# A change to a kernel

A Trainium2 kernel in Tile for eight cores. Each change is traced through the code before it is run; then its result is given, and at the end why.

## The inputs

From the reference program:

~~~python
D_MODEL = 1024
BATCH = 1
SEQ = 256
DEPTH = 1
DEC_BATCH = 1
DEC_SEQ = 512
PAST_LEN = 128
RET_HEADS = 8
RET_DK = 64
RET_DV = 64
RET_WIDTH = RET_HEADS * RET_DV
RET_CHUNK = 128
ROPE_BASE = 10000.0
HG_HEADS = 4
HG_DK = 128
HG_DV = 128
HG_KDIM = HG_HEADS * HG_DK
HG_WIDTH = HG_HEADS * HG_DV
HG_CHUNK = 64
HG_SUB = 8
D_FF = 2816
CONV_W = 3
EPS = 1e-6
IN_SPLITS = (RET_HEADS * RET_DK, RET_HEADS * RET_DK, RET_WIDTH, RET_WIDTH,
             HG_KDIM, HG_KDIM, HG_KDIM, HG_WIDTH, HG_WIDTH, D_MODEL, D_MODEL)
D_IN = 2 * RET_HEADS * RET_DK + 2 * RET_WIDTH + 3 * HG_KDIM + 2 * HG_WIDTH + 2 * D_MODEL
F32 = jnp.float32
kernel_name = "hybrid_retention_hgrn2_convffn_encoder"
_drawn_inputs = setup_float32
def setup_float32(seed: int = 0) -> dict:
    key = jax.random.key(0)
    ks = jax.random.split(key, 16)
    def dense(k, shape, fan_in):
        return jax.random.normal(k, shape, F32) * fan_in ** -0.5
    def gain(k, shape):
        return 1.0 + 0.02 * jax.random.normal(k, shape, F32)
    return {
        "x_prompt": jax.random.normal(ks[0], (BATCH, SEQ, D_MODEL), F32),
        "x_sample": jax.random.normal(ks[1], (DEC_BATCH, DEC_SEQ, D_MODEL), F32),
        "w_in": dense(ks[2], (DEPTH, D_MODEL, D_IN), D_MODEL),
        "lower_bounds": 0.1 * jax.random.normal(ks[3], (DEPTH + 1, 2, HG_KDIM), F32),
        "w_ret_norm": gain(ks[4], (DEPTH, RET_WIDTH)),
        "w_hg_norm": gain(ks[5], (DEPTH, HG_WIDTH)),
        "w_ret_up": dense(ks[6], (DEPTH, RET_WIDTH, D_MODEL), RET_WIDTH),
        "w_hg_up": dense(ks[7], (DEPTH, HG_WIDTH, D_MODEL), HG_WIDTH),
        "w_out": dense(ks[8], (DEPTH, D_MODEL, D_MODEL), D_MODEL),
        "norm_mix": gain(ks[9], (DEPTH, D_MODEL)),
        "norm_ffn": gain(ks[10], (DEPTH, D_MODEL)),
        "w_ffn_in": dense(ks[11], (DEPTH, D_MODEL, 2 * D_FF), D_MODEL),
        "conv_w": dense(ks[12], (DEPTH, CONV_W, D_FF), CONV_W),
        "conv_b": 0.01 * jax.random.normal(ks[13], (DEPTH, D_FF), F32),
        "w_ffn_down": dense(ks[14], (DEPTH, D_FF, D_MODEL), D_FF),
        "norm_final": gain(ks[15], (D_MODEL,)),
    }
def setup_float32(seed=0):
    import zlib
    import numpy as np
    out = dict(_drawn_inputs(seed))
    spreads = {}
    factors = {'lower_bounds': 8.0,
     'w_ret_norm': 28.754,
     'w_hg_norm': 27.09,
     'norm_mix': 3.305,
     'norm_ffn': 14.338,
     'conv_b': 39.736,
     'norm_final': 8.191}
    for name, (base, spread) in spreads.items():
        noise = np.random.default_rng([zlib.crc32(name.encode()), seed]).standard_normal(out[name].shape)
        drawn = base * np.exp(spread * noise) if base else spread * noise
        out[name] = jnp.asarray(drawn.astype(out[name].dtype))
    for name, factor in factors.items():
        out[name] = (out[name] * factor).astype(out[name].dtype)
    return out
def setup_inputs():
    return {k: jnp.asarray(v).astype(jnp.bfloat16) for k, v in setup_float32(0).items()}
~~~

## The kernel

This version passes the check below. Parts that the changes do not touch are left out, as marked.

~~~python
import ml_dtypes
import numpy as np
import concourse.bass as bass
from concourse import mybir
from concourse.replica_groups import get_cc_xor_peer_info
BF = mybir.dt.bfloat16
F32 = mybir.dt.float32
I32 = mybir.dt.int32
ALU = mybir.AluOpType
ACT = mybir.ActivationFunctionType
ALL = [list(range(8))]
EPS = 1e-6
RSQ = ACT.Abs_reciprocal_sqrt
EIGHT = ("core_a", "core_b", "hbm")
SMALL = (1, 2, 4, 8, 16, 32)
def input_shard_spec():
    return {
        "x_prompt": (None, EIGHT, None),
        "x_sample": (None, EIGHT, None),
        "lower_bounds": (None, None, EIGHT),
        "w_ret_norm": (None, EIGHT),
        "w_hg_norm": (None, EIGHT),
        "conv_w": (None, None, EIGHT),
        "conv_b": (None, EIGHT),
    }
def _tables():
# ... lines 27 to 30 left out
    pos_cos = np.tile(np.cos(ang), (4, 1))
    pos_sin = np.tile(np.sin(ang), (4, 1))
# ... lines 33 to 40 left out
    for blk in (0, 64):
        for m in range(32):
            perm[blk + m + 32, blk + m] = -1.0
            perm[blk + m, blk + m + 32] = 1.0
    ident = np.eye(128)
    place = np.zeros((128, 2, 128))
    for p in range(64):
# ... lines 48 to 77 left out
    masks = np.concatenate([masks, masks], axis=0)
    return trig.astype(bf), ident.astype(bf), mats.astype(bf), bsel.astype(bf), dec.astype(bf), masks
def kernel(tc, ins, outs):
    nc = tc.nc
# ... lines 82 to 88 left out
    V, S, G, PE, SP = nc.vector, nc.scalar, nc.gpsimd, nc.tensor, nc.sync
# ... lines 90 to 92 left out
    with ExitStack() as st:
        st.enter_context(tc.manual_schedule())
        cp = st.enter_context(tc.tile_pool(name="const", bufs=1))
        ps = st.enter_context(
            tc.tile_pool(name="ps", bufs=1, space=bass.MemoryType.PSUM)
        )
        BUFS = {"p0": 1, "p1": 1, "p2": 1, "p3": 1, "sm": 2, "fa": 1, "fb": 1}
        turn = {"fl": 0, "pj": 0}
        cycle = {"fl": ("fa", "fb"), "pj": ("p0", "p1", "p2", "p3")}
        def sm(name="sm", shape=(128, 512), dtype=F32, tag="sm"):
            if tag in cycle:
                turn[tag] += 1
                tag = cycle[tag][turn[tag] % len(cycle[tag])]
            return ps.tile(list(shape), dtype, name=name, tag=tag, bufs=BUFS[tag])
        def T(shape, dtype=BF, name=None, tag=None, bufs=1):
            if tag is None:
                return cp.tile(list(shape), dtype, name=name)
            return cp.tile(list(shape), dtype, name=name, tag=tag, bufs=bufs)
# ... lines 111 to 113 left out
        S.dma_start(out=xo[0:64, :], in_=ins["x_sample"][0])
        S.dma_start(out=xo[64:96, :], in_=ins["x_prompt"][0])
        pid = SP.partition_id()
        identt = T([128, 128], BF, "identt")
        SP.dma_start(out=identt[:], in_=ident_d[:, :])
        ident = identt[:]
        nm = T([128, 8], BF, "nm")
        SP.dma_start(out=nm[:], in_=ins["norm_mix"][0].rearrange("(k p) -> p k", p=128))
# ... lines 122 to 131 left out
        def col(off, n, mul):
            return w_in[:, :, bass.ds(pid * mul + off, n)]
# ... lines 134 to 150 left out
        def keep_warm(n, tag="sm"):
            p = sm("p_warm", tag=tag)
            for _ in range(n):
                PE.matmul(p[:], lhsT=dummy[:, 0:128], rhs=dummy[:], start=True, stop=True)
        def part_ms(ss, tag, prev=None):
            b = T([96, 1], F32, tag)
            if prev is None:
                V.tensor_scalar(b[:], ss, 1.0 / 1024, EPS, ALU.mult, ALU.add)
            else:
                V.scalar_tensor_tensor(b[:], ss, 1.0 / 1024, prev[:], ALU.mult, ALU.add)
            return b
        def row_rs(last, before, tag):
            rs = T([96, 1], F32, tag + "_rs")
            S.activation(rs[:], last, RSQ, bias=before[:], scale=1.0 / 1024)
            return rs
        def norm_transpose(halves_, rs, nw, dsts, tag, ptags=("sm", "sm")):
            diag = T([96, 96], BF, tag + "_diag", "diag")
            V.tensor_scalar(diag[:], ident[0:96, 0:96], rs[:], None, ALU.mult)
            pts = []
            for q in range(2):
# ... lines 171 to 178 left out
        AG = "R p k f -> S p k (R f)"
        A2A = "R p S f -> S p R f"
        class Exchange:
            def __init__(self, outs_):
                self.outs = outs_
                self.cm = tc.collective(replica_groups=ALL, shared_outs=[o[:] for o in outs_], sems=len(outs_))
                self.cc = self.cm.__enter__()
                self.inc = [None] * len(outs_)
            def gather(self, i, src, pat):
                self.inc[i] = self.cc.remote_dma_broadcast_einops(self.outs[i][:], src[:], remote_sem=self.cc.sems[i], repeat=pat)
            def scatter(self, i, src, pat):
                self.inc[i] = self.cc.remote_dma_broadcast_einops(self.outs[i][:], src[:], remote_sem=self.cc.sems[i], rearrange=pat)
            def wait(self, i):
                self.cc.wait_inc(self.cc.sems[i], self.inc[i], acquire=[self.outs[i][:]])
            def close(self):
                self.cm.__exit__(None, None, None)
        def gather_rows(srcs, dsts, sent=None, between=None):
            e = Exchange(dsts)
            for i in range(5):
                if sent and i == 4:
                    sent()
                e.gather(i, srcs[i], AG)
            for i in range(4):
                e.wait(i)
            if between:
                between()
            e.wait(4)
            e.close()
        src1 = [T([128, 2, 64], BF, f"hs{q}") for q in range(4)] + [T([128, 8, 32], BF, "hp")]
        HS = [T([128, 2, 512], BF, f"HS{q}", f"HS{q}") for q in range(4)]
        HP = T([128, 8, 256], BF, "HP", "HP")
# ... lines 210 to 254 left out
        def load_conv(t):
            n = 128 if t < 2 else 96
            SP.dma_start(out=cw[0:n, t, :], in_=ins["conv_w"][0][:, t * 128 : t * 128 + n].rearrange("w p -> p w"))
            SP.dma_start(out=cb[0:n, t : t + 1], in_=ins["conv_b"][:, t * 128 : t * 128 + n].rearrange("o p -> p o"))
        def load_up(i, q):
            SP.dma_start(out=w_up[:, 4 * i + 2 * q : 4 * i + 2 * q + 2, :], in_=ins[("w_ret_up", "w_hg_up")[i]][0].rearrange("(k p) c -> p k c", p=128)[:, 2 * q : 2 * q + 2])
# ... lines 261 to 269 left out
        def load_wo(q):
            SP.dma_start(out=w_o[:, 4 * q : 4 * q + 4, :], in_=ins["w_out"][0].rearrange("(k p) c -> p k c", p=128)[:, 4 * q : 4 * q + 4, :])
        def load_fu(q):
            SP.dma_start(out=w_fu[:, 4 * q : 4 * q + 4, 0:352], in_=w_ffn[:, 4 * q : 4 * q + 4, bass.ds(pid * 352, 352)])
        load_wo(0)
        load_fu(0)
        def proj_piece(p, w, c0, m, hs, q):
            for k in range(2):
                PE.matmul(p[0:m, 0:512], lhsT=w[:, 2 * q + k, c0 : c0 + m], rhs=hs[q][:, k, :], start=(q == 0 and k == 0), stop=(q == 3 and k == 1))
        def proj_s(p, w, c0, m, hs, q):
            proj_piece(p, w, c0, m, hs, 2 * q)
            proj_piece(p, w, c0, m, hs, 2 * q + 1)
        def proj_p(p, w, c0, m, hp):
            for k in range(8):
                PE.matmul(p[0:m, 0:256], lhsT=w[:, k, c0 : c0 + m], rhs=hp[:, k, :], start=(k == 0), stop=(k == 7))
        def proj(w, c0, m, hs, hp, name, tag="pj"):
            pS, pP = sm(name + "s", tag=tag), sm(name + "p", tag=tag)
            proj_s(pS, w, c0, m, hs, 0)
            proj_s(pS, w, c0, m, hs, 1)
            proj_p(pP, w, c0, m, hp)
            return pS, pP
        def proj2(ws, names, hs, hp):
            pS = [sm(n + "s", tag="pj") for n in names]
            pP = [sm(n + "p", tag="pj") for n in names]
            for qq in ((0,), (1,), (2, 3)):
                for p, (w, c0, m) in zip(pS, ws):
                    for q in qq:
                        proj_piece(p, w, c0, m, hs, q)
            for p, (w, c0, m) in zip(pP, ws):
                proj_p(p, w, c0, m, hp)
            return list(zip(pS, pP))
        SEG = ((0, 512, 64), (512, 256, 32))
        def rows(ap, f):
            return ap.rearrange("p (r f) -> p r f", f=f)
# ... lines 304 to 317 left out
        X = [T([128, 2, 768], BF, "XA", "XA"), T([128, 2, 768], BF, "XB", "XB")]
        Tf = {1: g, 2: T([128, 384], F32, "tf2")}
        Tx = {1: T([128, 2, 384, 1], BF, "tx1", "tx1", 2)}
        def key(e, i):
            r0, n, _ = SEG[i]
            if e is S:
                S.activation(Q0[64:128, r0 : r0 + n], sig[i][64:128, :], ACT.Identity, bias=oml[64:128, :], scale=noml[64:128, :])
            else:
                e.tensor_scalar(X[0][0:64, 1, r0 : r0 + n], sig[i][0:64, :], noml[0:64, :], oml[0:64, :], ALU.mult, ALU.add)
        def forget(e, i):
            r0, n, _ = SEG[i]
            e.tensor_scalar(g[0:64, r0 : r0 + n], sig[i][0:64, :], oml[0:64, :], low[0:64, :], ALU.mult, ALU.add)
            e.tensor_scalar(g[64:128, r0 + 1 : r0 + n], sig[i][64:128, 0 : n - 1], oml[64:128, :], low[64:128, :], ALU.mult, ALU.add)
        def query(i):
            r0, n, _ = SEG[i]
            V.tensor_tensor(Q0[0:64, r0 : r0 + n], p_q[i][0:64, 0:n], qs[i][0:64, :], ALU.mult)
            V.tensor_copy(X[0][64:128, 1, r0 : r0 + n], Q0[0:64, r0 : r0 + n])
        def pairs(i):
            r0, n, _ = SEG[i]
            gv = g[:, r0 : r0 + n].rearrange("p (b two) -> p two b", two=2)
            b0, b1 = r0 // 2, (r0 + n) // 2
            V.tensor_tensor(Tf[2][:, b0:b1], gv[:, 0], gv[:, 1], ALU.mult)
            G.tensor_copy(Tx[1][:, :, b0:b1, 0], gv)
        def first(i):
            r0, n, _ = SEG[i]
            V.tensor_tensor(X[0][:, 0, r0 : r0 + n], Q0[:, r0 : r0 + n], g[:, r0 : r0 + n], ALU.mult)
        S.activation(sig[0][:], p_f[0][:], ACT.Sigmoid)
        key(S, 0)
# ... lines 346 to 358 left out
        first(1)
        for i, (r0, n, _) in enumerate(SEG):
            S.copy(vT[64:128, r0 : r0 + n], p_q[i][64:128, 0:n])
        def total(s):
            Tf[s] = T([128, 768 // s], F32, f"tf{s}")
            tv = Tf[s // 2][:].rearrange("p (b two) -> p b two", two=2)
            V.tensor_tensor(Tf[s][:], tv[:, :, 0], tv[:, :, 1], ALU.mult)
        def spread(s):
            nb = 384 // s
            Tx[s] = T([128, 2, nb, s], BF, f"tx{s % 3}", f"tx{s % 3}", 2)
            tb = Tf[s][:, 0:1]
            G.tensor_copy(Tx[s][:], bass.AP(tb.tensor, tb.offset, [tb.ap[0], [1, 2], [2, nb], [0, s]]))
        spread(2)
        C64 = T([128, 6, 64], BF, "C64")
        A = T([128, 3328], BF, "A", "A")
        def diag_ap(p0, p1, c0, n):
            base = A[p0:p1, c0 : c0 + 1]
            return bass.AP(base.tensor, base.offset, [base.ap[0], [640, 6], [1, n]])
        def ablk(t):
            return 512 * t if t < 4 else 640 * t - 128 * (t - 4)
        def halves(x, s, changed):
            b = x[:, 0, 0:1]
            nb = 768 // (2 * s)
            if changed:
                return bass.AP(b.tensor, b.offset + s, [b.ap[0], [768 - s, 2], [2 * s, nb], [1, s]])
            return bass.AP(b.tensor, b.offset, [b.ap[0], [768 + s, 2], [2 * s, nb], [1, s]])
        def level_matmuls(x, s):
            pf = sm("plf", (128, 256), F32, "pj")[:, 0:192].rearrange("p (t i) -> p t i", t=6)
            pb = sm("plb", (128, 256), F32, "pj")[:, 0:192].rearrange("p (t i) -> p t i", t=6)
            for t in range(6):
                for hf in range(2):
                    c = t * 128 + hf * 64
                    o = slice(hf * 64, hf * 64 + 64)
                    def part(a, slot, par):
                        return x[a : a + 64, slot, c : c + 64].rearrange("p (b two i) -> p b two i", two=2, i=s)[:, :, par, :]
                    PE.matmul(pf[o, t, :].rearrange("p (b i) -> p b i", i=s), lhsT=x[0:64, 1, c : c + 64], rhs=part(0, 0, 1), start=True, stop=True)
                    PE.matmul(pb[o, t, :].rearrange("p (b i) -> p b i", i=s), lhsT=x[64:128, 0, c : c + 64], rhs=part(64, 1, 0), start=True, stop=True)
            return pf, pb
        def keep_scores(pp, s, par):
            mi = SMALL.index(s) + (0 if par else 6)
            V.copy_predicated(
                C64[:].rearrange("p t (b two i) -> p t b two i", two=2, i=s)[:, :, :, par, :],
                masks[:, mi : mi + 1, :].to_broadcast([128, 6, 32]).rearrange("p t (b i) -> p t b i", i=s),
                pp.rearrange("p t (b i) -> p t b i", i=s),
            )
        vb = T([128, 6, 128], BF, "vb")
        vr = T([128, 6, 64], BF, "vr")
        def values(u):
            pv = sm("pv", (128, 2, 128), F32)
            for q in range(2):
                t = 2 * u + q
                for k in range(8):
                    lh = HS[k // 2][:, k % 2, t * 128 : (t + 1) * 128] if t < 4 else HP[:, k, (t - 4) * 128 : (t - 3) * 128]
                    PE.matmul(pv[:, q, :], lhsT=lh, rhs=w_v[:, k, :], start=(k == 0), stop=(k == 7))
            S.copy(vb[:, 2 * u : 2 * u + 2, :], pv[:])
        def ret_values():
            pv = sm("pvr", (128, 6, 64), F32)
            for t in range(6):
                PE.matmul(pv[:, t, :], lhsT=vT[64:128, t * 128 : (t + 1) * 128], rhs=ident[64:128, 64:128], start=True, stop=True)
            S.copy(vr[:], pv[:])
        GT = T([128, 8, 96], BF, "GT")
        gwf = T([128, 1], F32, "gwf")
        pgw = T([128, 768], BF, "pgw", "w_v")
        def gate_out(p, gsig):
            G.tensor_copy(gwf[:], gw[:])
            for i, (r0, n, f) in enumerate(SEG):
                f0 = 0 if i == 0 else 64
                S.activation(pgw[:, r0 : r0 + n], p[i][:, 0:n], ACT.Copy, scale=gwf[:])
                G.tensor_tensor(GT[:, :, f0 : f0 + f], rows(pgw[:, r0 : r0 + n], f), rows(gsig[i][:], f), ALU.mult)
        AR = T([128, 2560], BF, "AR", "AR")
        kT = T([64, 768], BF, "kT")
        qT = T([64, 768], BF, "qT")
        def scores(t):
            w = 512 if t < 4 else 256
            q0 = 0 if t < 4 else 512
            jt = t if t < 4 else t - 4
            c0 = t * 512 if t < 4 else 2048 + (t - 4) * 256
            pc = sm("pc")
            PE.matmul(pc[:, 0:w], lhsT=kT[:, t * 128 : (t + 1) * 128], rhs=qT[:, q0 : q0 + w], start=True, stop=True)
            V.tensor_tensor(AR[:, c0 : c0 + w], pc[:, 0:w], dec[:, 384 - 128 * jt : 384 - 128 * jt + w], ALU.mult)
        def filler():
            qS, qP = sm("p_qks", tag="fl"), sm("p_qkp", tag="fl")
            qk = T([128, 768], BF, "qk")
            r1 = T([128, 768], BF, "r1")
            r2 = T([128, 768], BF, "r2")
            proj_s(qS, w_qk, 0, 128, HS, 0)
# ... lines 445 to 458 left out
            proj_p(pP, w_rg, 0, 128, HP)
            V.tensor_tensor(r1[:], qk[:], trig[:, 0, :], ALU.mult)
            yield
            prs = [sm("p_rot") for _ in SEG]
            for pr, (r0, n, _) in zip(prs, SEG):
                PE.matmul(pr[:, 0:n], lhsT=perm, rhs=r2[:, r0 : r0 + n], start=True, stop=False)
                PE.matmul(pr[:, 0:n], lhsT=ident, rhs=r1[:, r0 : r0 + n], start=False, stop=True)
            yield
            for pr, (r0, n, _) in zip(prs, SEG):
                S.copy(kT[:, r0 : r0 + n], pr[64:128, 0:n])
                V.tensor_copy(qT[:, r0 : r0 + n], pr[0:64, 0:n])
            S.activation(gsig[0][:], pS[:], ACT.Sigmoid)
            S.activation(gsig[1][:], pP[:, 0:256], ACT.Sigmoid)
# ... lines 472 to 475 left out
        RO = T([128, 8, 96], BF, "RO")
        ROr = T([128, 8, 96], BF, "ROr")
        OB = T([128, 8, 96], BF, "OB")
        OBr = T([128, 8, 96], BF, "OBr")
        GG = [T([128, 8, 96], BF, f"GG{i}") for i in range(2)]
# ... lines 481 to 493 left out
        for s in SMALL:
# ... lines 495 to 497 left out
            if prev:
                keep_scores(prev[1], prev[0], 1)
            V.tensor_copy(halves(xn, s, False), halves(x, s, False))
            if prev:
                keep_scores(prev[2], prev[0], 0)
# ... lines 503 to 519 left out
        V.tensor_tensor(halves(xn, 64, True), halves(x, 64, True), Tx[64][:], ALU.mult)
        V.tensor_copy(halves(xn, 64, False), halves(x, 64, False))
        pl = sm("pl", (128, 6, 64), F32)
        for t in range(6):
# ... lines 524 to 528 left out
        x, xn = xn, x
        V.tensor_scalar(xn[:, 0, 384:512], x[:, 0, 384:512], Tf[128][:, 2:3], None, ALU.mult)
        V.tensor_scalar(xn[:, 1, 0:128], x[:, 1, 0:128], Tf[128][:, 1:2], None, ALU.mult)
        V.tensor_copy(xn[:, 0, 256:384], x[:, 0, 256:384])
        V.tensor_copy(xn[:, 1, 128:256], x[:, 1, 128:256])
        pbs = [sm("p128", tag="pj") for _ in range(2)]
        for t in range(6):
            dst = pbs[t % 2][:, 128 * (t // 2) : 128 * (t // 2) + 128]
            if t % 2 == 0:
                PE.matmul(dst, lhsT=x[0:64, 1, t * 128 : (t + 1) * 128], rhs=x[0:64, 0, (t + 1) * 128 : (t + 2) * 128], start=True, stop=True)
            else:
                PE.matmul(dst, lhsT=x[64:128, 0, t * 128 : (t + 1) * 128], rhs=x[64:128, 1, (t - 1) * 128 : t * 128], start=True, stop=True)
        next(fill)
        pcs = [sm("p256", tag="pj") for _ in range(2)]
        for t in range(4):
            dst = pcs[t // 2][:, (t % 2) * 256 : (t % 2 + 1) * 256]
            if t < 2:
                PE.matmul(dst, lhsT=xn[0:64, 1, t * 128 : (t + 1) * 128], rhs=xn[0:64, 0, 256:512], start=True, stop=True)
            else:
                PE.matmul(dst, lhsT=xn[64:128, 0, t * 128 : (t + 1) * 128], rhs=xn[64:128, 1, 0:256], start=True, stop=True)
        next(fill)
        ab = A[:, 0:1]
        for q in range(2):
            V.tensor_copy(
                bass.AP(ab.tensor, ab.offset + 128 + 384 * q, [ab.ap[0], [1280, 3], [1, 128]]),
                pbs[q][:, 0:384].rearrange("p (u i) -> p u i", u=3),
            )
        for w in range(2):
            (V.tensor_copy, S.copy)[w](
                bass.AP(ab.tensor, ab.offset + 256 + 768 * w, [ab.ap[0], [512, 2], [1, 256]]),
                pcs[w][:].rearrange("p (q i) -> p q i", q=2),
            )
        next(fill)
        pS, pP = sm("p_hgs", tag="pj"), sm("p_hgp", tag="pj")
        for t in range(4):
            PE.matmul(pS[:], lhsT=vb[:, t, :], rhs=A[:, ablk(t) : ablk(t) + 512], start=(t == 0), stop=(t == 3))
        S.copy(OB[:, :, 0:64], rows(pS[:], 64))
        for t in range(4, 6):
            PE.matmul(pP[:, 0:256], lhsT=vb[:, t, :], rhs=A[:, ablk(t) : ablk(t) + 256], start=(t == 4), stop=(t == 5))
        V.tensor_copy(OB[:, :, 64:96], rows(pP[:, 0:256], 32))
        e1.scatter(1, OB, A2A)
        def load_fv(q):
            SP.dma_start(out=w_fv[:, 4 * q : 4 * q + 4], in_=w_ffn[:, 4 * q : 4 * q + 4, bass.ds(pid * 352 + 2816, 320)])
        G.tensor_copy(w_fu[0:1, 4, 0:1], OB[0:1, 0, 0:1])
        load_fu(1)
        def merge_gate_out(i, j, p):
            _, n, f = SEG[j]
            S.activation(GG[i][:, :, 64 * j : 64 * j + f], rows(p[:, 0:n], f), ACT.Sigmoid)
        ga = sm("p_gas", tag="pj"), sm("p_gap", tag="pj")
        scores(0)
        scores(1)
        proj_s(ga[0], w_ga, 0, 128, HS, 0)
        scores(2)
        scores(3)
        proj_s(ga[0], w_ga, 0, 128, HS, 1)
        merge_gate_out(0, 0, ga[0])
        scores(4)
        scores(5)
        pS, pP = sm("p_rets", tag="pj"), sm("p_retp", tag="pj")
        for j in range(2):
            for q in range(2):
                t = 2 * j + q
                PE.matmul(pS[64 * q : 64 * q + 64, :], lhsT=vr[:, t, :], rhs=AR[:, t * 512 : (t + 1) * 512], start=(j == 0), stop=(j == 1))
        S.copy(RO[:, :, 0:64], rows(pS[:], 64))
        for q in range(2):
            PE.matmul(pP[64 * q : 64 * q + 64, 0:256], lhsT=vr[:, 4 + q, :], rhs=AR[:, 2048 + q * 256 : 2048 + (q + 1) * 256], start=True, stop=True)
        S.copy(RO[:, :, 64:96], rows(pP[:, 0:256], 32))
        e1.scatter(2, RO, A2A)
        G.tensor_copy(w_o[0:1, 4, 0:1], RO[0:1, 0, 0:1])
        load_wo(1)
        load_fv(0)
        load_fv(1)
        proj_p(ga[1], w_ga, 0, 128, HP)
        merge_gate_out(0, 1, ga[1])
        e1.scatter(3, GG[0], A2A)
        gb = sm("p_gbs", tag="fa"), sm("p_gbp", tag="fb")
        e1.wait(0)
        e1.wait(1)
        e1.wait(2)
        def gather_heads(src, at, name, tag):
            pp = sm(name, (128, 4, 96), F32, tag)
            for hf in range(2):
                a, lh = (slice(0, 128), fold[0]) if at is None else (slice(at, at + 64), ident[at : at + 64, at : at + 64])
                PE.matmul(pp[64 * hf : 64 * hf + 64], lhsT=lh, rhs=src[a, hf::2, :], start=True, stop=True)
            return pp
        osum = T([128, 4, 96], F32, "osum")
        V.tensor_tensor(osum[:], OBr[:, 0::2, :], OBr[:, 1::2, :], ALU.add)
        osq = [T([128, 4, 96], BF, f"osq{i}") for i in range(2)]
        S.activation(osq[1][:], osum[:], ACT.Square)
        pgr = gather_heads(GTr, 0, "pgr", "sm")
        pgh = gather_heads(GTr, 64, "pgh", "pj")
        rgate = T([128, 4, 96], BF, "rgate")
        V.tensor_copy(rgate[:], pgr[:])
        ppr = gather_heads(ROr, None, "ppr", "sm")
        S.activation(osq[0][:], ppr[:], ACT.Square)
        S.activation(warm[:], warm[:], RSQ)
        org = T([128, 4, 96], F32, "org")
        V.tensor_tensor(org[:], ppr[:], rgate[:], ALU.mult)
        ohg = T([128, 4, 96], F32, "ohg")
        V.tensor_tensor(ohg[:], osum[:], pgh[:], ALU.mult)
        proj_s(gb[0], w_gb, 0, 128, HS, 0)
        pss = sm("pss", (128, 256), F32, "pj")
        for k in range(8):
            PE.matmul(pss[0:12, 0:96], lhsT=sel[:, k, :], rhs=osq[k // 4][:, k % 4, :], start=(k == 0), stop=(k == 7))
        irms = T([12, 96], BF, "irms")
        S.activation(irms[:], pss[0:12, 0:96], RSQ, bias=epsc[0:12, :])
        proj_s(gb[0], w_gb, 0, 128, HS, 1)
        merge_gate_out(1, 0, gb[0])
        def bcast_rms(i, tag):
            prb = sm("prb", tag=tag)
            for k in range(4):
                PE.matmul(prb[:, 96 * k : 96 * k + 96], lhsT=bsel[:, 4 * i + k, :], rhs=irms[:], start=True, stop=True)
            return prb
        ret_hg = [T([128, 4, 96], BF, n) for n in ("retT", "hgo")]
        for i, o in enumerate((org, ohg)):
            prb = bcast_rms(i, "sm")
            V.tensor_tensor(ret_hg[i][:].rearrange("p h f -> p (h f)"), o[:].rearrange("p h f -> p (h f)"), prb[:, 0:384], ALU.mult)
        proj_p(gb[1], w_gb, 0, 128, HP)
        merge_gate_out(1, 1, gb[1])
        e1.scatter(4, GG[1], A2A)
        G.tensor_copy(w_d[2][0:1, 0, 0:1], GG[1][0:1, 0, 0:1])
        SP.dma_start(out=w_d[2][0:96, 0:6], in_=wdv[256:352, 0:6])
        for q in range(2):
            SP.dma_start(out=w_d[2][96:128, 3 * q : 3 * q + 3], in_=wdv[256:352, 6 + q].rearrange("(j p) n -> p j n", p=32))
        SP.dma_start(out=w_fu[:, :, 352:384], in_=w_ffn[:, :, bass.ds(pid * 352 + 3136, 32)])
        S.activation(warm[:], warm[:], RSQ)
        for i in range(3, 5):
            e1.wait(i)
        e1.close()
        nff = T([128, 8], F32, "nff")
        G.tensor_copy(nff[:], nf[:])
        cwf = T([128, 3, 3], F32, "cwf")
        cbf = T([128, 3], F32, "cbf")
        for t in range(3):
            n = 128 if t < 2 else 96
            G.tensor_copy(cwf[0:n, t, :], cw[0:n, t, :])
            G.tensor_copy(cbf[0:n, t : t + 1], cb[0:n, t : t + 1])
        COLS = ((0, 512), (512, 256), (768, 256))
        ROWS = (slice(0, 64), slice(64, 96))
        pm = [[(0, 6, sm("p_mix", tag="sm")), (6, 2, sm("p_mix", tag="sm"))], [(0, 8, sm("p_mix", tag="fb"))]]
        mg = [[T([128, 4, f], BF, f"mg{s}_{q}") for q in range(2)] for s, (_, _, f) in enumerate(SEG)]
        m12 = [[T([128, 8, f], BF, f"m{i}_{s}") for s, (_, _, f) in enumerate(SEG)] for i in range(2)]
        def up(i, s, ms):
            w, f = (w_ru, w_hu)[i], SEG[s][2]
            pu = sm("p_u", tag="pj")
            for j, m in enumerate(ms):
                for k in range(4):
                    PE.matmul(pu[:, f * j : f * j + f], lhsT=w[:, k, m * 128 : m * 128 + 128], rhs=ret_hg[i][:, k, ROWS[s]], start=(k == 0), stop=(k == 3))
            mm = slice(ms[0], ms[-1] + 1)
            V.tensor_tensor(m12[i][s][:, mm, :], rows(pu[:, 0 : f * len(ms)], f), GGr[i][:, mm, ROWS[s]], ALU.mult)
            if i == 1:
                for q in range(ms[0] // 4, ms[-1] // 4 + 1):
                    V.tensor_tensor(mg[s][q][:], m12[0][s][:, 4 * q : 4 * q + 4, :], m12[1][s][:, 4 * q : 4 * q + 4, :], ALU.add)
        def own_x(s):
            f = SEG[s][2]
            for k0, nk, p in pm[s]:
                for k in range(nk):
                    c = 128 * (k0 + k)
                    PE.matmul(p[:, f * k : f * k + f], lhsT=xo[ROWS[s], c : c + 128], rhs=ident[ROWS[s], ROWS[s]], start=(k == 0), stop=False)
        def out_proj(s, q):
            f = SEG[s][2]
            for k0, nk, p in pm[s]:
                for k in range(nk):
                    c = 128 * (k0 + k)
                    for m in range(4 * q, 4 * q + 4):
                        PE.matmul(p[:, f * k : f * k + f], lhsT=w_o[:, m, c : c + 128], rhs=mg[s][q][:, m - 4 * q, :], start=False, stop=(k == nk - 1 and m == 7))
        up(0, 0, range(8))
        up(1, 0, range(4))
        up(1, 0, range(4, 8))
        up(0, 1, range(8))
        w_d[0] = T([128, 8, 1024], BF, "w_d0", "w16a")
        w_d[1] = T([128, 8, 1024], BF, "w_d1", "w16b")
        def load_wd(t, r0, r1, after=None):
            if after is not None:
                G.tensor_copy(w_d[t][0:1, r0, 0:1], after)
            SP.dma_start(out=w_d[t][:, r0:r1], in_=wdv[t * 128 : t * 128 + 128, r0:r1])
        own_x(0)
        out_proj(0, 0)
        out_proj(0, 1)
        xw = T([128, 8, 32], F32, "xw")
        sq2 = [T([128, 8, f], BF, f"n2_sq{s}") for s, (_, _, f) in enumerate(SEG)]
        rs2 = [T([128, f], F32, f"n2_rs{s}") for s, (_, _, f) in enumerate(SEG)]
        hb = T([128, 8, 96], BF, "hb", "w_qk")
        def squares(s):
            f = SEG[s][2]
            for k0, nk, p in pm[s]:
                S.activation(sq2[s][:, k0 : k0 + nk, :], rows(p[:, 0 : f * nk], f), ACT.Square)
                if s:
                    V.tensor_tensor(xw[:], rows(p[:, 0 : f * nk], f), nf[:].unsqueeze(2).to_broadcast([128, nk, f]), ALU.mult)
        def row_scale(s):
            f = SEG[s][2]
            pq = sm("p_sq", tag="fa")
            for k in range(8):
                PE.matmul(pq[:, 0:f], lhsT=mean[:], rhs=sq2[s][:, k, :], start=(k == 0), stop=(k == 7))
            S.activation(rs2[s][:], pq[:, 0:f], RSQ, bias=epsc[:])
        def keep_h(s):
            f = SEG[s][2]
            for k0, nk, p in pm[s]:
                S.copy(hb[:, k0 : k0 + nk, ROWS[s]], rows(p[:, 0 : f * nk], f))
        squares(0)
        up(1, 1, range(8))
        row_scale(0)
        own_x(1)
        out_proj(1, 0)
        src2 = [T([128, 2, 64], BF, f"hs2{q}") for q in range(4)] + [T([128, 8, 32], BF, "hp2")]
        py = [sm("p_y", tag=f"p{i}") for i in range(3)]
        def residual(w):
            for k in range(8):
                i = 0 if k < 4 else k // 2 - 1
                c = 128 * k - COLS[i][0]
                PE.matmul(py[i][0:96, c : c + 128], lhsT=w[:, k, :], rhs=ident, start=(c == 0), stop=False)
        for k in range(8):
            k0, _, p = pm[0][k // 6]
            V.scalar_tensor_tensor(src2[k // 2][:, k % 2, :], p[:, 64 * (k - k0) : 64 * (k - k0) + 64], nff[:, k : k + 1], rs2[0][:], ALU.mult, ALU.mult)
        keep_h(0)
        keep_warm(1, "fa")
        HS2 = [T([128, 2, 512], BF, f"HS2{q}", f"HS{q}") for q in range(4)]
        HP2 = T([128, 8, 256], BF, "HP2", "HP")
        e2 = Exchange(HS2 + [HP2])
        for i in range(4):
            e2.gather(i, src2[i], AG)
        load_wd(0, 0, 2, src2[3][0:1, 0, 0:1])
        for i in range(4):
            e2.wait(i)
        FN = (128, 128, 96)
        acr = [[T([128, 8, f], BF, f"acr{t}_{i}") for t in range(3)] for i, (_, _, f) in enumerate(SEG)]
        def pack(i):
            a = acr[i][2]
            for q in range(2):
                for j in range(3):
                    V.tensor_copy(a[96:128, 3 * q + j, :], a[32 * j : 32 * j + 32, 6 + q, :])
        def conv(t, i, p):
            n, w = FN[t], SEG[i][1]
            a = T([128, w], F32, f"a{t}_{i}", ("sig", "qs", "X")[t] + ("AB"[i] if t == 2 else str(i)))
            S.activation(a[0:n, :], p[0:n, 0:w], ACT.Identity, bias=cbf[0:n, t : t + 1], scale=cwf[0:n, t, 1:2])
            V.scalar_tensor_tensor(a[0:n, 1:w], p[0:n, 0 : w - 1], cwf[0:n, t, 0:1], a[0:n, 1:w], ALU.mult, ALU.add)
            V.scalar_tensor_tensor(a[0:n, 0 : w - 1], p[0:n, 1:w], cwf[0:n, t, 2:3], a[0:n, 0 : w - 1], ALU.mult, ALU.add)
            return a
        def gelu(t, i, a):
            n, w = FN[t], SEG[i][1]
            o = T([128, w], BF, f"ge{t}_{i}")
            S.activation(o[0:n, :], a[0:n, :], ACT.Gelu_apprx_tanh)
            return o
        def mult_v(t, i, o, p):
            w, f = SEG[i][1:]
            ac = T([FN[t], 8, f], BF, f"ac{t}_{i}")
            if t < 2:
                V.tensor_tensor(ac[:], rows(o[:], f), rows(p[:, 0:w], f), ALU.mult)
            else:
                pc, pd = p
                V.tensor_tensor(ac[64:96], rows(o[64:96, :], f), rows(pc[96:128, 0:w], f), ALU.mult)
                for h in range(2):
                    V.tensor_tensor(ac[0:64, 4 * h : 4 * h + 4, :], rows(o[0:64, h * w // 2 : (h + 1) * w // 2], f), rows(pd[64 * h : 64 * h + 64, 0 : w // 2], f), ALU.mult)
            e3.scatter(3 * i + t, ac, A2A)
        def proj_last(p, i):
            w = SEG[i][1] // 2
            for k in range(8):
                x = HP2[:, k, :] if i else HS2[k // 2][:, k % 2, :]
                for h in range(2):
                    PE.matmul(p[64 * h : 64 * h + 64, 0:w], lhsT=w_fv[:, k, 256:320], rhs=x[:, h * w : (h + 1) * w], start=(k == 0), stop=(k == 7))
        pu = [sm("p_u", tag=n) for n in ("sm", "sm", "p3")]
        for q in range(4):
            for t in range(3):
                proj_piece(pu[t], w_fu, 128 * t, 128, HS2, q)
            if q == 0:
                out_proj(1, 1)
                squares(1)
            if q == 1:
                row_scale(1)
                V.tensor_tensor(src2[4][:], xw[:], rs2[1][:].unsqueeze(1).to_broadcast([128, 8, 32]), ALU.mult)
                keep_h(1)
                S.activation(warm[:], warm[:], ACT.Gelu_apprx_tanh)
                e2.gather(4, src2[4], AG)
                for t, r0, r1 in ((0, 2, 5), (0, 5, 8), (1, 0, 4), (1, 4, 8)):
                    load_wd(t, r0, r1, HS2[3][0:1, 0, 0:1])
                e2.wait(4)
                e2.close()
            if q == 2:
                residual(hb)
        e3 = Exchange([acr[i][t][0 : FN[t]] for i in range(2) for t in range(3)])
        pv = []
        for t in range(2):
            pv.append(sm("p_v", tag=("fb", "fa")[t]))
            for q in range(2):
                proj_s(pv[t], w_fv, 128 * t, 128, HS2, q)
        a = [conv(0, 0, pu[0]), conv(1, 0, pu[1])]
        o = [gelu(0, 0, a[0])]
        a.append(conv(2, 0, pu[2]))
        o += [gelu(1, 0, a[1]), gelu(2, 0, a[2])]
        pv.append(sm("p_v", tag="sm"))
        proj_last(pv[2], 0)
        mult_v(0, 0, o[0], pv[0])
        mult_v(1, 0, o[1], pv[1])
        mult_v(2, 0, o[2], (pu[2], pv[2]))
        a, o = [], []
        for t in range(3):
            pu[t] = sm("p_u", tag=("sm", "fb", "fa")[t])
            proj_p(pu[t], w_fu, 128 * t, 128, HP2)
            a.append(conv(t, 1, pu[t]))
            if t:
                o.append(gelu(t - 1, 1, a[t - 1]))
        o.append(gelu(2, 1, a[2]))
        for t in range(2):
            pv[t] = sm("p_v", tag=("p3", "sm")[t])
            proj_p(pv[t], w_fv, 128 * t, 128, HP2)
            mult_v(t, 1, o[t], pv[t])
        pv[2] = sm("p_v", tag="sm")
        proj_last(pv[2], 1)
        mult_v(2, 1, o[2], (pu[2], pv[2]))
        S.activation(warm[:], warm[:], RSQ)
        for j in range(6):
            e3.wait(j)
            if j % 3 == 2:
                pack(j // 3)
        e3.close()
        finS = T([128, 4, 1024], BF, "finS", "A")
        finP = T([128, 2, 1024], BF, "finP", "HP")
        KT = [(t, r) for t in range(3) for r in range((8, 8, 6)[t])]
        class Tail:
            def __init__(self, i):
                self.i, self.f = i, SEG[i][2]
                f = self.f
                self.o = slice(64 * i, 64 * i + f)
                self.sb = [T([128, n], BF, f"dn{i}_{c}") for c, (_, n) in enumerate(COLS)]
                self.z = T([128, 1024], BF, f"z{i}", ("trig", "w_v")[i])
                self.yo = T([128, 1024], BF, f"yo{i}", ("AR", "g")[i])
                self.ss = T([128, 3], F32, f"yss{i}")
                self.pd, self.ms = {}, None
            def down(self, c, lo=0, hi=11):
                c0, n = COLS[c]
                f, g = self.f, 128 // self.f
                if lo == 0:
                    self.pd[c] = sm("p_dn", tag=(("fb", "fa", "p3"), ("sm", "sm", "fb"))[self.i][c])
                def one(j, q, a, b, start, stop):
                    t, r = KT[j]
                    PE.matmul(
                        self.pd[c][f * q : f * q + f, a:b],
                        lhsT=acr[self.i][t][:, r, :],
                        rhs=w_d[t][:, r, c0 + a : c0 + b],
                        start=start,
                        stop=stop,
                    )
                if self.i == 0:
                    for j in range(lo, hi):
                        for q in range(2):
                            one(2 * j + q, q, 0, n, j == 0, j == 10)
                    return
                for j in range(lo, min(hi, 4)):
                    for q in range(4):
                        one(4 * j + q, q, 0, n, j == 0, False)
                if hi > 4:
                    half = [(q % 2 * n // 2, q % 2 * n // 2 + n // 2) for q in range(4)]
                    for q in range(4):
                        one(16 + q, q, *half[q], False, False)
                    for q in range(4):
                        one(16 + q, q, *half[q - 1], False, False)
                    for q in range(4):
                        one(20 + q // 2, q, *half[q], False, True)
            def evac(self, c, copy):
                c0, n = COLS[c]
                copy(self.sb[c][:, 0:n], self.pd[c][:, 0:n])
            def back(self, c):
                c0, n = COLS[c]
                PE.matmul(py[c][self.o, 0:n], lhsT=fold[self.i], rhs=self.sb[c][:, 0:n], start=False, stop=True)
            def square(self, c):
                c0, n = COLS[c]
                yj = T([128, n], BF, f"yj{self.i}_{c}", f"sq{c % 2}", 1)
                S.activation(yj[self.o, :], py[c][self.o, 0:n], ACT.Square, accum_out=self.ss[self.o, c : c + 1])
            def scaled(self, c):
                c0, n = COLS[c]
                V.tensor_tensor(self.z[self.o, c0 : c0 + n], py[c][self.o, 0:n], nfin[self.o, c0 : c0 + n], ALU.mult)
            def mean(self, c):
                b = T([128, 1], F32, f"yms{self.i}_{c}")
                if self.ms is None:
                    V.tensor_scalar(b[self.o, :], self.ss[self.o, c : c + 1], 1.0 / 1024, EPS, ALU.mult, ALU.add)
                else:
                    V.scalar_tensor_tensor(b[self.o, :], self.ss[self.o, c : c + 1], 1.0 / 1024, self.ms[self.o, :], ALU.mult, ALU.add)
                self.ms = b
            def finish(self):
                rs = T([128, 1], F32, f"yrs{self.i}")
                o = self.o
                S.activation(rs[o, :], self.ss[o, 2:3], RSQ, bias=self.ms[o, :], scale=1.0 / 1024)
                n = (1024, 832)[self.i]
                V.tensor_scalar(self.yo[o, 0:n], self.z[o, 0:n], rs[o, :], None, ALU.mult)
                if n < 1024:
                    S.activation(self.yo[o, n:1024], self.z[o, n:1024], ACT.Copy, scale=rs[o, :])
            def stats(self, c):
                self.square(c)
                self.scaled(c)
                if c < 2:
                    self.mean(c)
        ts, tp = Tail(0), Tail(1)
        ts.down(0)
        ts.evac(0, S.copy)
        ts.down(1)
        ts.evac(1, S.copy)
        ts.back(0)
        ts.stats(0)
        ts.down(2, 0, 7)
        ts.back(1)
        ts.down(2, 7)
        ts.evac(2, S.copy)
        ts.stats(1)
        tp.down(0, 0, 2)
        ts.back(2)
        tp.down(0, 2)
        ts.stats(2)
        ts.finish()
        tp.evac(0, S.copy)
        tp.down(1)
        tp.evac(1, V.tensor_copy)
        tp.back(0)
        tp.stats(0)
        tp.down(2, 0, 3)
        tp.back(1)
        tp.down(2, 3)
        tp.evac(2, S.copy)
        tp.stats(1)
        tp.back(2)
        tp.stats(2)
        tp.finish()
        out_s = outs[1][0].rearrange("(s p) n -> p s n", p=128)
        out_p = outs[0][0].rearrange("(s p) n -> p s n", p=128)
        with tc.collective(replica_groups=ALL, shared_outs=[finS[:], finP[:]], sems=4) as cc:
            for i, (tail, fin, per) in enumerate(((ts, finS, 2), (tp, finP, 4))):
                f, out = tail.f, (out_s, out_p)[i]
                with tc.If(pid == 0):
                    SP.dma_start(out=out[0:f, 0, :], in_=tail.yo[tail.o, :])
                for part in range(2):
                    for arm in tc.SwitchCoreId([mybir.EngineType.Pool], n=128):
                        rank = arm.logical % 8
                        if rank and rank // 4 == part:
                            to0 = get_cc_xor_peer_info(arm.logical, rank, node_id_4=arm.node_id_4)
                            p0 = rank % per * f
                            cc.remote_dma(
                                fin[p0 : p0 + f, rank // per, :],
                                tail.yo[tail.o, :],
                                remote_sem=cc.sems[2 * i + part],
                                pid=to0.peer_pid,
                                routing_id=to0.peer_routing_id,
                                dma_engine_mask=to0.peer_dma_mask,
                            )
                        elif rank == 0:
                            due = sum(
                                get_cc_xor_peer_info(arm.logical + r, r, node_id_4=arm.node_id_4).peer_dma_mask.bit_count()
                                for r in range(max(1, 4 * part), 4 * part + 4)
                            )
                            if i == 0 and part == 0:
                                cc.wait_entry_barrier(synchronizes=[])
                            half = fin[:, 4 // per * part : 4 // per * (part + 1), :]
                            cc.wait_inc(cc.sems[2 * i + part], due, acquire=[half])
                    with tc.If(pid == 0):
                        s0, s1 = 4 // per * part, 4 // per * (part + 1)
                        if part == 0:
                            SP.dma_start(out=out[f:128, 0, :], in_=fin[f:128, 0, :])
                            s0 = 1
                        if s1 > s0:
                            SP.dma_start(out=out[:, s0:s1, :], in_=fin[:, s0:s1, :])
~~~

## The check

Each version is built for the chip and then run in the instruction-level simulator with its race detector on. The run must end, and the outputs must be finite and agree with the reference within bounds. A version can fail by a data race, a semaphore race, a deadlock, NaN or inf, wrong values, a read of memory that it has not written, or a refusal by the build. The simulator fills memory that was never written with NaN and refuses most reads of bytes that still belong to an earlier tile. Tile gives a tile its slot at its first write; tiles of one tag take their slots in the order in which the code first writes them, while other ready work may be reordered; a deadlock over slots is found when the kernel is built.

## Change 1, to the kernel above

~~~diff
--- before.py
+++ after.py
@@ -726,21 +726,25 @@
             for k0, nk, p in pm[s]:
                 S.copy(hb[:, k0 : k0 + nk, ROWS[s]], rows(p[:, 0 : f * nk], f))
         squares(0)
+        keep_h(0)
         up(1, 1, range(8))
         row_scale(0)
         own_x(1)
-        out_proj(1, 0)
         src2 = [T([128, 2, 64], BF, f"hs2{q}") for q in range(4)] + [T([128, 8, 32], BF, "hp2")]
         py = [sm("p_y", tag=f"p{i}") for i in range(3)]
-        def residual(w):
+        def residual(s):
             for k in range(8):
                 i = 0 if k < 4 else k // 2 - 1
                 c = 128 * k - COLS[i][0]
-                PE.matmul(py[i][0:96, c : c + 128], lhsT=w[:, k, :], rhs=ident, start=(c == 0), stop=False)
+                PE.matmul(py[i][ROWS[s], c : c + 128], lhsT=hb[:, k, ROWS[s]], rhs=ident, start=(c == 0), stop=False)
+        residual(0)
+        out_proj(1, 0)
+        out_proj(1, 1)
         for k in range(8):
             k0, _, p = pm[0][k // 6]
             V.scalar_tensor_tensor(src2[k // 2][:, k % 2, :], p[:, 64 * (k - k0) : 64 * (k - k0) + 64], nff[:, k : k + 1], rs2[0][:], ALU.mult, ALU.mult)
-        keep_h(0)
+        squares(1)
+        keep_h(1)
         keep_warm(1, "fa")
         HS2 = [T([128, 2, 512], BF, f"HS2{q}", f"HS{q}") for q in range(4)]
         HP2 = T([128, 8, 256], BF, "HP2", "HP")
@@ -748,8 +752,6 @@
         for i in range(4):
             e2.gather(i, src2[i], AG)
         load_wd(0, 0, 2, src2[3][0:1, 0, 0:1])
-        for i in range(4):
-            e2.wait(i)
         FN = (128, 128, 96)
         acr = [[T([128, 8, f], BF, f"acr{t}_{i}") for t in range(3)] for i, (_, _, f) in enumerate(SEG)]
         def pack(i):
@@ -791,20 +793,18 @@
             for t in range(3):
                 proj_piece(pu[t], w_fu, 128 * t, 128, HS2, q)
             if q == 0:
-                out_proj(1, 1)
-                squares(1)
-            if q == 1:
                 row_scale(1)
                 V.tensor_tensor(src2[4][:], xw[:], rs2[1][:].unsqueeze(1).to_broadcast([128, 8, 32]), ALU.mult)
-                keep_h(1)
                 S.activation(warm[:], warm[:], ACT.Gelu_apprx_tanh)
                 e2.gather(4, src2[4], AG)
                 for t, r0, r1 in ((0, 2, 5), (0, 5, 8), (1, 0, 4), (1, 4, 8)):
-                    load_wd(t, r0, r1, HS2[3][0:1, 0, 0:1])
+                    load_wd(t, r0, r1, src2[4][0:1, 0, 0:1])
+                for i in range(4):
+                    e2.wait(i)
                 e2.wait(4)
                 e2.close()
             if q == 2:
-                residual(hb)
+                residual(1)
         e3 = Exchange([acr[i][t][0 : FN[t]] for i in range(2) for t in range(3)])
         pv = []
         for t in range(2):
~~~

### Trace

1. Hunks in the diff's order.
- `keep_h(0)` moves to just after `squares(0)`: ScalarE reads `pm[0]` (two `sm` banks) and writes `hb[:, :, 0:64]`.
- `residual` takes a segment `s` and writes `py[i][ROWS[s], ...]` (tags p0, p1, p2). `residual(0)` runs before `out_proj(1, 0)`.
- `out_proj(1, 1)`, `squares(1)` and `keep_h(1)` move ahead of the exchange; they touch `pm[1]` (tag fb), `xw`, `sq2[1]` and `hb[:, :, 64:96]`.
- The loop `for i in range(4): e2.wait(i)` after the gathers goes. It reappears inside `if q == 0`, after the `proj_piece` calls of that trip.
- `row_scale(1)`, the write of `src2[4]` and `e2.gather(4, ...)` move from q = 1 to q = 0.
- Four `load_wd` calls take `src2[4]` in place of `HS2[3]` as their `after`.
- `residual(hb)` at q = 2 becomes `residual(1)`.

2. Is `hb` written before it is read? `keep_h(0)` runs over `pm[0]`: (k0, nk) = (0, 6), then (6, 2), so k = 0..7 of columns 0:64 are filled from banks that `out_proj(0, 1)` finished. `residual(0)` reads `hb[:, k, 0:64]`, k = 0..7. `keep_h(1)` fills columns 64:96 from `(0, 8, fb)`, and `residual(1)` reads those. Every column has its producer first, under the same name.

3. Does splitting `residual` break the accumulation in `py`? k = 0: i = 0, c = 0, start True. k = 3: c = 384. k = 4: i = 1, c = 0, start True. k = 5: c = 128. k = 6: i = 2, c = 0. k = 7: c = 128. For s = 0 the outputs are partitions 0:64, quadrants 0 and 1; for s = 1, partitions 64:96, quadrant 2. The Trainium skill's PSUM page says that a first matmul clears bits only over the bank and the quadrants it writes. `residual(1)` with start at c = 0 therefore leaves the bits of quadrants 0 and 1 set. Later `back` writes `py[c][self.o]` with start False, onto 0:64 and 64:96. The operands are `hb` [128, 64] or [128, 32] against `ident` [128, 128], both bf16 in SBUF, so shapes agree. The sums stay whole.

4. Can the earlier first write of `py` hang on a slot? The previous owners of p0, p1 and p2 are `up` tiles from the pj cycle. The last, `up(1, 1, range(8))`, comes before, and its VectorE product depends on nothing later. No pj tile is requested after `py`; `pu[2]` uses p3 by name, as does the later `p_v`. No wait points backwards here.

5. Are the other banks free in turn? `row_scale(0)` uses fa, then `keep_warm(1, "fa")`, then `row_scale(1)` uses fa. Each earlier one is read by `rs2` or needs no reader. `pu[0]` and `pu[1]` take both `sm` slots from `pm[0]`, whose last readers are `keep_h(0)` and the `src2` loop, both already issued. `pm[1]` in fb is read by `squares(1)` and `keep_h(1)` before `pv[0]` takes fb. The slots close.

6. Is `pm[1]` complete before `squares(1)`? `own_x(1)` starts at k = 0, `out_proj(1, 0)` adds m = 0..3 and `out_proj(1, 1)` adds m = 4..7 with stop at k = 7. `mg[1][1]` comes from `up(1, 1, range(8))`, whose i = 1 branch runs q = 0 and 1. All of it precedes.

7. The new `after` operand: `G.tensor_copy(w_d[t][0:1, r0, 0:1], after)` reads `src2[4][0:1, 0, 0:1]`, a bf16 SBUF element that the `V.tensor_tensor` a few lines above wrote. GpSimd may read SBUF, and the copied byte pair is then overwritten by the weight load of the same row. Values are unaffected.

8. Now the moved waits. Before the change, the order was gathers 0..3, waits 0..3, then `proj_piece`. After it, the code order is:
- `e2 = Exchange(HS2 + [HP2])`, then `e2.gather(i, src2[i], AG)` for i = 0..3;
- `load_wd(0, 0, 2, ...)`;
- q = 0: `proj_piece(pu[t], w_fu, 128 * t, 128, HS2, 0)` for t = 0, 1, 2;
- only then `row_scale(1)`, gather 4, `e2.wait(0..3)`, `e2.wait(4)`, `e2.close()`.

9. What does the q = 0 trip read? `proj_piece` issues `rhs=hs[q][:, k, :]` with k = 0, 1, that is `HS2[0][:, 0, :]` and `HS2[0][:, 1, :]`, all 512 columns, for three t: six matmuls. Those 512 columns are eight ranks times 64, so seven eighths come from other cores.

10. Does any line before those reads order them after arrival? `Exchange.wait` is the one place with `wait_inc(self.cc.sems[i], self.inc[i], acquire=[self.outs[i][:]])`, and for i = 0 it is now issued after the matmuls. The gather calls start this core's own sends; finishing them says nothing of a peer's send into this core. The DMA page of the Trainium skill says data has landed only once the full increment has arrived. The dependencies of the matmuls (`w_fu`, the `sm` and p3 slots) concern local work. `load_wd(0, 0, 2, src2[3]...)` follows the local `src2` and is no fence for remote data either.

11. Could a remaining line close it by accident? For q = 1, 2 and 3, `HS2[1..3]` are read after the q = 0 block with waits 0..3, so those trips are ordered. In q = 0 the block comes after all three `proj_piece` calls. The acquire in `e2.wait(0)` orders later readers, not the six already issued. PE reads of `HS2[0]` and the peers' DMA writes of the same SBUF bytes are thus unordered on every core and every schedule.

12. What shows first? The slot of tag HS0 held `HS[0]`, the old normalised rows. An early read could get those bytes, which might be reported as another tile's data; it could also give wrong numbers. The underlying fault is that a remote write and a local read have nothing between them, which the race detector looks for whatever the arrival time.

13. Does the rest of e2 stay sound? Gather 4 on `sems[4]` has its own `inc`, and waits use one semaphore per index, so no semaphore is shared within e2. `wait(4)` depends on `row_scale(1)`, whose inputs exist before the exchange, so no cycle arises among the cores.

14. Weighing: the `py` split, bank turns and early `hb` all close. The certain fault is the six q = 0 matmuls over `HS2[0]` issued before `e2.wait(0)`. The forecast is a data race in SBUF between the peers' gather writes and the PE reads; a stale-tile read refusal is the next most likely form of the same fault.

Verdict before the run: it fails with a data race (chance of passing: 5 in 100).

### Result

The version failed with a data race.

~~~text
concourse.bass_interp.WorkerRaceCondition: Worker process crashed during simulation: 2 (exit code 1), 5 (exit code 1)
Worker 2 raised bass_rust.RaceCondition: Multi-core race on HS20_1238: prior op issued by core 1, current op issued by core 1 (detected on core 1)
READ(HS20_1238) without proper synchronization with prior op WRITE(HS20_1238) that updates collective_2_88 to 18, but this READ only waited on collective_2_88 >= 16.
Prior Instruction I-1245 :  PL RemoteDMABroadcastHostgenTriggerAnt wait:S[monotonic_255]>=R[Pool_monotonic_255_cnt] out=[dt.bfloat16@HS20_1238_set:[[1024, 128], [1, 1024]]] in=[dt.bfloat16@hs20_1145_set:[[128, 128], [1, 128]]] contiguous_bytes=128 remote_sem=103 remote_sem_name=collective_2_88 local_sem_update=SyncUpdate(sync_type='semaphore', id=122, ant_name='DMAHOSTGEN1_88', update_mode='sem-add-imm', update_value=16, update_reg=None) src_stride_d=0 src_stride_i=262144 src_stride_j=128 dst_stride_s=128 dst_stride_i=262144 dst_stride_j=1024 dim_i=128 dim_j=2 dst_shared=False cce=0 cce_dtype= [cut]
Current Instruction I-1260 :  PE Matmult wait:S[DVE_88]>=95 out=[dt.float32@p_u_1257_set:[[512, 128], [1, 512]]] in=[dt.bfloat16@HS20_1238_set:[[1024, 128], [1, 512]], dt.bfloat16@w_fu_231_set:[[3072, 128], [1, 128]]] start_tensor_calc=True stop_tensor_calc=False tile_size=(128, 128) tile_position=(0, 0) ldweights=False  layer=timed_kernel
Prior Instruction Traceback:
File "kernel.py", line 753, in kernel
e2.gather(i, src2[i], AG)
File "kernel.py", line 188, in gather
self.inc[i] = self.cc.remote_dma_broadcast_einops(self.outs[i][:], src[:], remote_sem=self.cc.sems[i], repeat=pat)
~~~

## Trying a fix

Steps 8 to 10 hold the fault. The message's WRITE, I-1245, is `e2.gather(0, ...)` into `HS20_1238`, taking `collective_2_88` to 18; the READ, I-1260, is a matmul of the q = 0 trip with `w_fu`, ordered only after 16, an earlier total. The repair declares waits 0 to 3 before the first `proj_piece`; wait 4 may stay, as `HP2` is read later.

~~~diff
--- before.py
+++ after.py
@@ -753,4 +753,6 @@
             e2.gather(i, src2[i], AG)
         load_wd(0, 0, 2, src2[3][0:1, 0, 0:1])
+        for i in range(4):
+            e2.wait(i)
         FN = (128, 128, 96)
         acr = [[T([128, 8, f], BF, f"acr{t}_{i}") for t in range(3)] for i, (_, _, f) in enumerate(SEG)]
@@ -800,6 +802,4 @@
                 for t, r0, r1 in ((0, 2, 5), (0, 5, 8), (1, 0, 4), (1, 4, 8)):
                     load_wd(t, r0, r1, src2[4][0:1, 0, 0:1])
-                for i in range(4):
-                    e2.wait(i)
                 e2.wait(4)
                 e2.close()
~~~

Each declared wait makes later reads of its `HS2` tile wait for the full count and holds no engine, so all four `proj_piece` trips are ordered and gather 4 can still go out. Tiles and slots are unchanged. The residual split keeps its quadrants apart. A risk left is that the weight loads no longer make GpSimd wait for `HS2[3]`, which could expose a semaphore race with `e3`; indices 0 to 2 never had such a fence, so that weighs little. Chance of passing: 88 in 100.

The patched version passed the check.

The run confirms that the two hunks together cure the fault: the q = 0 matmuls now follow waits 0 to 3. It tested neither hunk alone, and the patched version was not run on a chip. `HS2[1]` to `HS2[3]` are first read after both places of the waits. What goes is the late place of the waits, whose overlap was the race; the rest of change 1 stays.

## Why change 1 failed

The settled rule for `wait_inc` decides the case: by default the call runs nothing, and of this core's accesses to the `acquire=` buffer only those that come after it wait for the count. Before the change, the loop of waits 0 to 3 stood ahead of the q loop, so every `proj_piece` over `HS2` came after its own wait.

On a chip this does harm: no printed wait makes the matmul await arrival, and the DMA page says data has landed only at the full increment. PE could multiply old bytes of the slot tagged `HS0`. Wrong output on a chip was not run.

The trace in hindsight. The forecast before the first run was right for the right cause. Steps 8 to 11 decided it, and they hold. Steps 10 and 14 look at peers' sends; the reported writer is core 1's own broadcast, which the same missing wait leaves open. Step 12's doubt over the form is settled: the race detector spoke first. The patched version keeps the split `residual`, the early `keep_h(0)` and the `src2[4]` operand and passes, so the simulator found nothing against the closures of steps 2 to 7 or the no-cycle claim of step 13.

To carry over. When a change moves `e.wait(i)` calls into or past a loop, check every read of each gathered buffer that now comes before its wait, the first trip's included, because of the accesses to its `acquire=` buffer `wait_inc` by default orders only those that come after it.
